# A change to a kernel

A Trainium2 kernel in raw Bass. Each change is traced through the code before it is run; then its result is given, and at the end why.

## The inputs

From the reference program:

~~~python
D_MODEL = 1024
BATCH = 1
SEQ = 512
DEPTH = 1
N_MEM = 256
A_HEADS = 8
HEAD_DIM = 64
A_WIDTH = A_HEADS * HEAD_DIM
IDX_HEADS = 4
IDX_DIM = 64
TOPK_MAX = 256
Q_BLOCK = 128
B_GROUPS = 8
B_WIDTH = D_MODEL - A_WIDTH
CONV_B_WIDTH = 31
MIX_WIDTH = A_WIDTH + B_WIDTH
ROPE_THETA = 500000.0
ROT_DIM = HEAD_DIM // 4
CROSS_HEADS = 4
CROSS_HEAD_DIM = D_MODEL // CROSS_HEADS
D_FF = 2816
FFN_CONV_WIDTH = 3
EPS = 1e-6
IN_SPLITS = (A_WIDTH, HEAD_DIM, HEAD_DIM, IDX_HEADS * IDX_DIM, IDX_DIM, IDX_HEADS, 2 * B_WIDTH)
IN_COLS = sum(IN_SPLITS)
CHUNK = 64
MIX_WIDTH_2 = D_MODEL
LRU_WIDTH = MIX_WIDTH_2 // 2
ATT_WIDTH = MIX_WIDTH_2 - LRU_WIDTH
LRU_BLOCKS = 8
LRU_BLOCK_W = LRU_WIDTH // LRU_BLOCKS
CONV_W = 4
LRU_C = 8.0
ATT_HEADS = 8
ATT_HEAD_DIM = ATT_WIDTH // ATT_HEADS
D_FF_2 = -(-8 * D_MODEL // (3 * 256)) * 256
IN_COLS_2 = 2 * LRU_WIDTH + 3 * ATT_WIDTH
_drawn_inputs = setup_inputs
def setup_inputs(seed=0):
    out = dict(first_inputs(seed))
    for name, value in second_inputs(seed + 1).items():
        if name != "x":
            out[name + "_2"] = value
    return out
def setup_inputs(seed=0):
    import zlib
    import numpy as np
    out = dict(_drawn_inputs(seed))
    spreads = {}
    factors = {'norm_mix_g': 2.844,
     'ln_b_g': 3.506,
     'ln_b_b': 3.075,
     'norm_cross_g': 8.0,
     'norm_mem_g': 8.0,
     'norm_ffn_g': 3.397,
     'ffn_conv_b': 4.715,
     'b_rg_2': 50.956,
     'b_ig_2': 27.656}
    for name, (base, spread) in spreads.items():
        noise = np.random.default_rng([zlib.crc32(name.encode()), seed]).standard_normal(out[name].shape)
        drawn = base * np.exp(spread * noise) if base else spread * noise
        out[name] = __import__('jax').numpy.asarray(drawn.astype(out[name].dtype))
    for name, factor in factors.items():
        out[name] = (out[name] * factor).astype(out[name].dtype)
    return out
~~~

## The kernel

This version passes the check below. Parts that the changes do not touch are left out, as marked.

~~~python
import numpy as np
import concourse.bass as bass
from concourse import mybir
from contextlib import ExitStack
F32 = mybir.dt.float32
F32R = mybir.dt.float32r
I32 = mybir.dt.int32
ALU = mybir.AluOpType
ACT = mybir.ActivationFunctionType
P = 128
T = 512
QB = T // P
D = 1024
KB = D // P
F = 2816
FB = F // P
FH = FB // 2
HALF = 64
A_HEADS = 8
IDX_HEADS = 4
TOPK = 128
MB = 256 // P
X_HEADS = 4
X_KB = 256 // P
TAPS = 31
TAPS_FFN = 3
TAPS_LRU = 4
EPS = 1e-6
NEG = -1e30
CHOSEN = -3e38
ROUND = 1.5 * 2.0 ** 23
TWO_PI = (6.28125, 0.0019350051879882812, 3.0199159819567e-07)
GEMMS = (("in", 16), ("kc", 8), ("vc", 8), ("out", 8), ("qc", 8), ("oc", 8), ("ffn", 2 * FB),
         ("down", 16), ("in2", 20), ("out2", 8), ("ffn2", 2 * FB), ("down2", 16))
CHUNK, TILE = {}, {}
_c = _t = 0
for _name, _n in GEMMS:
    CHUNK[_name], TILE[_name] = _c, _t
    _c += _n
    _t += _n // 2 if _name.startswith("down") or _name == "vc" else 2 * _n if _name == "out2" else _n
CHUNKS, TILES = _c, _t
PARAMS = (("g_mix", KB), ("g_cross", KB), ("g_mem", KB), ("g_ffn", KB), ("g_final", KB),
# ... lines 43 to 46 left out
PCOL = {}
# ... lines 48 to 51 left out
PCOLS = _p
class Steps:
    def __init__(self, eng, sem):
        self.eng, self.sem, self.at = eng, sem, 0
    def step(self, ins):
        ins.then_inc(self.sem, 1)
        self.at = self.at + 1
    def settle(self, lag=0):
        self.eng.wait_ge(self.sem, self.at - lag)
    def then(self, ins):
        self.step(ins)
        self.settle()
    def run(self, first, end, each, body):
        start = self.at
        with self.eng.Fori(first, end) as i:
            self.at = start + (i - first) * each
            body(i)
        self.at = start + (end - first) * each
def build(nc, w8, w11, x, mem, positions, params, blockdiag, out):
    ctx = ExitStack()
    with ctx:
        def sb(name, shape, dt=F32, where=ctx):
            return where.enter_context(nc.sbuf_tensor(name, shape, dt))
        def sem(name):
            return ctx.enter_context(nc.semaphore(name))
# ... lines 77 to 91 left out
        row_factor = sb("row_factor", [P, T])
        square = sb("square", [P, T])
        square_sum = sb("square_sum", [P, T])
        def col(name, n=0, width=1):
            c = PCOL[name]
            return par[:, c + n:c + n + width]
        def dcol(name, n):
            return par[:, bass.ds(PCOL[name] + n, 1)]
# ... lines 100 to 157 left out
        xprob = sb("xprob", [P, 3, MB * P], where=s2)
        xprobT = sb("xprobT", [P, 2, MB, T], where=s2)
        zeros = sb("zeros", [P, MB * P], where=s2)
        s2.close()
        s12.close()
        s3 = ExitStack()
        h_high = sb("h_high", [P, FB, T], F32R, s3)
        h_low = sb("h_low", [P, FB, T], F32R, s3)
        gated = sb("gated", [P, 528], where=s3)
        work = sb("work", [P, 2, T], where=s3)
        y_tok = sb("y_tok", [P, QB, D], where=s3)
        s3.close()
        s4 = ExitStack()
        y_high = sb("y_high", [P, KB, T], F32R, s4)
        y_low = sb("y_low", [P, KB, T], F32R, s4)
        lru_weights = sb("lru_weights", [P, 2, 4, P], where=s4)
        lru_gate = sb("lru_gate", [P, 4, T], where=s4)
        q2 = sb("q2", [P, 4, T], where=s4)
        k2 = sb("k2", [P, 4, T], where=s4)
        vT2 = sb("vT2", [P, T], where=s4)
        v2 = sb("v2", [P, QB, A_HEADS, P], where=s4)
        xc = sb("xc", [P, 4, T], where=s4)
        gates = sb("gates", [P, 2, T], where=s4)
        inverse_sum = sb("inverse_sum", [P, 4, T], where=s4)
        out_factor = sb("out_factor", [P, T], where=s4)
        stay = sb("stay", [P, 2, T], where=s4)
        take = sb("take", [P, 3, T], where=s4)
        left = sb("left", [P, T], where=s4)
        takeT = sb("takeT", [P, 2, T], where=s4)
        lru_in = sb("lru_in", [P, 4, TAPS_LRU + T], where=s4)
        s4.close()
        acc = ctx.enter_context(nc.psum_tensor("acc", [P, 2, T], F32))
        aux = [ctx.enter_context(nc.psum_tensor(f"aux{i}", [P, T], F32)) for i in range(6)]
        chunk_landed = [sem("chunk_landed0"), sem("chunk_landed1")]
        weight_high = sem("weight_high")
        weight_low = sem("weight_low")
        chunk_done = sem("chunk_done")
        tile_out = [sem("tile_out0"), sem("tile_out1")]
# ... lines 196 to 279 left out
        v2_clear = sem("v2_clear")
        sticks = sem("sticks")
# ... lines 282 to 293 left out
        OP = {"x": 0, "mem": 8, "a": 16, "out": 20, "oc": 28, "wo": 36, "h": 44,
              "down": 66, "ylru": 74, "yatt": 78, "out2": 82, "h2": 90}
        SQ = {"out": 0, "wo": 8, "down": 16, "ylru": 32, "yatt": 36, "out2": 40, "down2": 48}
        RT = {"out": 0, "wo": 1, "down": 2, "ylru": 4, "yatt": 5, "out2": 6, "down2": 7}
        DSA = [(qb, h) for qb in range(QB) for h in range(A_HEADS)]
        CROSS = [(h, qb) for h in range(X_HEADS) for qb in range(QB)]
        STICK = [(p, qb, sub) for p in range(4) for qb in range(QB) for sub in range(2)]
        CONV = [(n, k) for n in range(3) for k in range(TAPS)]
        CONV_STEPS = 24
        LN_MEAN, LN_VAR, LN_OUT, LN_LOW = 26, 28, 30, 31
        OUT_FIRST = 32
        DSA_STEPS = len(DSA) + 5
        def taps_before(step):
            return min(4 * min(step, CONV_STEPS) if step < CONV_STEPS else len(CONV), len(CONV))
        def turn_step(qb):
            return min(A_HEADS * qb + 11, DSA_STEPS - 2)
        def turns_before(j):
            return sum(turn_step(qb) < j + 2 for qb in range(QB))
        def prob_bank(j):
            return aux[2 + (j + turns_before(j)) % 2]
        def turn_bank(qb):
            return aux[2 + (min(turn_step(qb) - 1, len(DSA)) + qb) % 2]
        PROBT_USES = sorted([(j + 2, 0, j) for j in range(len(DSA))]
                            + [(turn_step(qb), 1, qb) for qb in range(QB)])
        def products_before(step):
            return min(step + 1 if step <= 2 * KB else
                       2 * KB + 1 + (step - 2 * KB) * (TAPS - 2 * KB - 1) // (CONV_STEPS - 2 * KB), TAPS)
        CROSS_PLAN = [("query", 0, 0, 8), ("query", 1, 0, 4), ("factor", 0), ("query", 1, 4, 8)]
# ... lines 322 to 327 left out
        for step, piece in enumerate(((0, 0, 2), (0, 2, 4), (1, 0, 2), (1, 2, 4), (0, 4, 5), (0, 5, 6),
                                      (1, 4, 5), (1, 5, 6), ()), 12):
# ... lines 330 to 334 left out
        REC_PLAN = []
        def pieces(n):
            return [("tile", n, 2 * k, 2 * k + 2) for k in range(4)]
# ... lines 338 to 347 left out
        AFTER = {0: [("late", 2)], 1: [("hidden", 0), ("square", 0)], 2: [("late", 3)],
# ... lines 349 to 364 left out
        for step in range(24, 36):
# ... lines 366 to 370 left out
        SQUARES = [item for item in REC_PLAN if item[0] in ("square", "att_square")]
        def squares_before(*item):
            return SQ["ylru"] + SQUARES.index(item)
        SPREAD = 4
        INDEX = [(qb, h) for qb in range(1, QB) for h in range(IDX_HEADS)]
        def w8_chunk(c):
            return w8[bass.ds(c, 1)].rearrange("a p n -> (a p) n")
        def w_of(step):
            return (DSA[step][0] + 1) * P
# ... lines 380 to 382 left out
            def load(m, s, src, cols):
                sp.wait_ge(weight_low, 2 * m + s - 1)
                sp.dma_start(weights_raw[:, s, 0:cols], src).then_inc(chunk_landed[s], 16)
# ... lines 386 to 410 left out
        def _(pool):
            made = [0]
            def then(ins):
                made[0] += 1
                ins.then_inc(consts_ready, 1)
                pool.wait_ge(consts_ready, made[0])
            g = nc.gpsimd
# ... lines 418 to 436 left out
            def low(m, s, cols):
                pool.wait_ge(weight_high, 2 * m + s + 1)
                g.tensor_tensor(weights_low[:, s, 0:cols], weights_raw[:, s, 0:cols],
                                weights_high[:, s, 0:cols].bitcast(F32), ALU.subtract
                                ).then_inc(weight_low, 1)
            def lows(first, end, cols):
                with pool.Fori(first // 2, end // 2) as m:
                    for s in range(2):
                        low(m, s, cols)
            def conv_tap(k):
                pool.wait_ge(products, k + 1)
                if k > 1:
                    pool.wait_ge(last_conv_steps, k - 1)
                g.tensor_tensor(conv[:, 3], conv[:, 3], product[:, k % 2], ALU.add
                                ).then_inc(last_conv_steps, 1)
            def scale_glu(i):
                n, s = i // 2, i % 2
                pool.wait_ge(tile_out[s], TILE["in"] // 2 + 4 + n + 1)
                t = gate[:, n] if s else glu[:, n, TAPS - 1:TAPS - 1 + T]
                g.tensor_tensor(t, t, row_factor[:], ALU.mult).then_inc(glu_scaled, 1)
            glu_tile = CHUNK["in"] + 8
            lows(0, glu_tile + 2, KB * P)
            for i in range(8):
                low((glu_tile + 2 + i) // 2, i % 2, KB * P)
                scale_glu(i)
            for c in range(CHUNK["kc"] + 2, CHUNK["out"] + 2):
                low(c // 2, c % 2, KB * P)
                conv_tap(c - CHUNK["kc"] - 1)
            for k in range(CHUNK["out"] - CHUNK["kc"] + 1, TAPS):
                conv_tap(k)
            for first, end, cols in ((CHUNK["out"] + 2, CHUNK["down"], KB * P),
                                     (CHUNK["down"], CHUNK["in2"], FH * P),
                                     (CHUNK["in2"], CHUNK["in2"] + 2, KB * P)):
                lows(first, end, cols)
            pool.wait_ge(chunk_done, CHUNK["in2"])
            for b in range(QB):
                g.memset(v2[:, b], 0.0).then_inc(v2_clear, 1)
                low(CHUNK["in2"] // 2 + 1 + b // 2, b % 2, KB * P)
            for first, end, cols in ((CHUNK["in2"] + 6, CHUNK["down2"], KB * P),
                                     (CHUNK["down2"], CHUNKS, FH * P)):
                lows(first, end, cols)
        NCONST = 14
        @block.scalar
        def _(act):
            a = nc.scalar
            own = Steps(act, act_steps)
            act.dma_start(par[:, 0:PCOLS], params).then_inc(params_in, 16)
            act.dma_start(sine[:].bitcast(I32), positions.partition_broadcast(P)).then_inc(positions_in, 16)
            def high(m, s, cols=KB * P):
                act.wait_ge(chunk_landed[s], 16 * (m + 1))
                act.wait_ge(chunk_done, 2 * m + s - 1)
                a.copy(weights_high[:, s, 0:cols], weights_raw[:, s, 0:cols]).then_inc(weight_high, 1)
            def high_next(m, s, cols=KB * P):
                high(m + 1, s, cols)
            def tile_done(m, s):
                act.wait_ge(chunk_done, 2 * m + s + 1)
            def first_high(s):
                act.wait_ge(chunk_landed[s], 16)
                a.copy(weights_high[:, s, 0:KB * P], weights_raw[:, s, 0:KB * P]).then_inc(weight_high, 1)
# ... lines 496 to 504 left out
            def row_roots(first, end):
                for tt in range(first, end):
                    act.wait_ge(x_in[tt], 16)
                    own.step(a.activation(xn_tok[:, tt], x_tok[:, tt], ACT.Square,
                                          accum_out=tok_sum[:, tt:tt + 1]))
                own.settle()
                a.activation(tok_root[:, first:end], tok_sum[:, first:end], ACT.Sqrt, scale=1.0 / D,
                             bias=eps).then_inc(token_root, 1)
            def first_out(n, dst):
                high_next(n // 2, n % 2)
                tile_done(n // 2, n % 2)
                a.copy(dst, acc[:, n % 2]).then_inc(tile_out[n % 2], 1)
            first_out(0, kv[:])
            row_roots(0, QB + MB)
# ... lines 519 to 532 left out
            act.wait_ge(vwi_done, 1)
            a.copy(v_tok[:], aux[4][:].rearrange("p (b f) -> p b f", f=P)[:, :, HALF:P]).then_inc(v_out, 1)
            act.wait_ge(vwi_done, 2)
            a.mul(wi[:], aux[5][:].rearrange("p (b f) -> p b f", f=P)[:, :, HALF:HALF + IDX_HEADS],
                  IDX_HEADS ** -0.5).then_inc(v_out, 1)
            for n, (qb, h) in enumerate(INDEX):
# ... lines 539 to 542 left out
                a.activation(rel[:, n % 2, 0:(qb + 1) * P], bank[:, 0:(qb + 1) * P], ACT.Relu,
                             scale=HALF ** -0.5).then_inc(rel_ready, 1)
            act.wait_ge(angle_ready, 3)
            a.activation(sp[:, 0:4], sp[:, 0:4], ACT.Exp, scale=-1.0).then_inc(softplus_exp, 1)
            for n in range(4):
                m, s = 2 + n // 2, n % 2
                high_next(m, s)
                tile_done(m, s)
                a.copy(qT[:, n], acc[:, s]).then_inc(tile_out[s], 1)
            def glu_sigmoid(n):
                act.wait_ge(glu_scaled, 2 * n + 2)
                a.activation(gate[:, n], gate[:, n], ACT.Sigmoid).then_inc(glu_gate, 1)
            for n in range(4):
                m = 4 + n
                high_next(m, 0)
                tile_done(m, 0)
                a.copy(glu[:, n, TAPS - 1:TAPS - 1 + T], acc[:, 0]).then_inc(tile_out[0], 1)
                high_next(m, 1)
                tile_done(m, 1)
                a.copy(gate[:, n], acc[:, 1]).then_inc(tile_out[1], 1)
                if n:
                    glu_sigmoid(n - 1)
            glu_sigmoid(3)
            def kc_tile(n):
                m, s = CHUNK["kc"] // 2 + n // 2, n % 2
                high_next(m, s)
                a.copy(kcT[:, n], acc[:, s, 0:MB * P]).then_inc(tile_out[s], 1)
            def vc_tile(n):
                m, s = CHUNK["vc"] // 2 + n // 2, n % 2
                high_next(m, s)
                if n % 4 == 3:
                    for b in range(MB):
                        act.wait_ge(chunk_done, CHUNK["vc"] + n + 1)
                        a.copy(vc[:, b, n // 4 * T:(n // 4 + 1) * T], acc[:, b]).then_inc(tile_out[b], 1)
            def conv_product(k):
                src, weight = glu[:, 3, k:k + T], col("conv_w", 3 * TAPS + k)
                if k == 0:
                    act.wait_ge(glu_ready, 1)
                    ins = a.activation(conv[:, 3], src, ACT.Identity, scale=weight, bias=col("conv_b", 3))
                else:
                    if k >= 3:
                        act.wait_ge(last_conv_steps, k - 2)
                    ins = a.activation(product[:, k % 2], src, ACT.Copy, scale=weight)
                ins.then_inc(products, 1)
            conv_product(0)
            for step in range(DSA_STEPS):
# ... lines 589 to 631 left out
            def take_root(rt, bank, width):
                act.wait_ge(sums_ready, rt + 1)
                a.activation(tok_root[:, 0:QB], bank[:, 0:QB], ACT.Sqrt, scale=1.0 / width, bias=eps
                             ).then_inc(root_ready, 1)
            def residual_tile(m, s, n, sq, op, gain, dst):
                act.wait_ge(tile_out[s], m + 1)
                if sq is not None:
                    act.wait_ge(summed, sq + n)
                    a.activation(square[:], residual[:, bass.ds(n, 1)], ACT.Square
                                 ).then_inc(squared, 1)
                a.activation(dst[:, bass.ds(n, 1)], residual[:, bass.ds(n, 1)], ACT.Copy,
                             scale=dcol(gain, n)).then_inc(operand_high, 1)
            def residual_gemm(name, sq, op, gain, dst):
                first = CHUNK[name] // 2
                tile = TILE[name] // 2
                with act.Fori(0, KB // 2) as i:
                    for s in range(2):
                        high_next(first + i, s)
                        residual_tile(tile + i, s, 2 * i + s, sq, op, gain, dst)
# ... lines 651 to 681 left out
            residual_gemm("oc", SQ["wo"], OP["wo"], "g_ffn", a_high)
            def ffn(name, dst, last_cols, rt, base_):
                def pair(m, n, first=False, cols=KB * P):
                    high_next(m, 0, cols)
                    if first:
                        take_root(rt, aux[0], D)
                    if name == "ffn":
                        act.wait_ge(gate_ready, n + 1)
                    else:
                        act.wait_ge(tile_out[0], TILE[name] // 2 + n + 1)
                    a.activation(work[:, 0], work[:, 0], ACT.Silu).then_inc(silu_ready, 1)
                    high_next(m, 1, cols)
                    act.wait_ge(hidden_ready, base_ + n + 1)
                    a.copy(dst[:, bass.ds(n, 1)], work[:, bass.ds(1, 1)]).then_inc(operand_high, 1)
                base = CHUNK[name] // 2
                pair(base, 0, first=True)
# ... lines 698 to 701 left out
            def down_tile(m, t, s, n, next_cols):
                high(m + 1, 0, next_cols)
                high(m + 1, 1, next_cols)
                act.wait_ge(tile_out[s], t + 1)
                act.wait_ge(summed, SQ["down"] + 2 * n)
                a.activation(square[:], residual[:, bass.ds(n, 1)], ACT.Square).then_inc(squared, 1)
                a.activation(work[:, bass.ds(0, 1)], residual[:, bass.ds(n, 1)], ACT.Square,
                             scale=dcol("g_final", n)).then_inc(squared, 1)
                a.activation(a_high[:, bass.ds(n, 1)], residual[:, bass.ds(n, 1)], ACT.Copy,
                             scale=both_gains[:, bass.ds(n, 1)]).then_inc(operand_high, 1)
# ... lines 712 to 725 left out
            def gelu(n):
                act.wait_ge(tile_out[n % 2], t0 + 2 + n // 2 + 1)
                a.activation(lru_gate[:, n], lru_gate[:, n], ACT.Gelu_apprx_tanh).then_inc(gelu_ready, 1)
            def squares(src, n, before_, count, sem_):
                act.wait_ge(sem_, count)
                act.wait_ge(summed, before_)
                a.activation(square[:], src[:, n], ACT.Square).then_inc(squared, 1)
            def high_parts(src, block0):
                for n in range(4):
                    act.wait_ge(y_scaled, block0 + n + 1)
                    a.copy(y_high[:, block0 + n], src[:, n]).then_inc(operand_high, 1)
            def stick_step(step):
                if step % 8 == 3 and step > 3:
                    p = step // 8 - 1
                    act.wait_ge(stick_heads, 8 * (p + 1))
                    a.copy(q2[:, p], aux[4][:]).then_inc(att_out, 1)
                if step < len(STICK):
                    p, qb, sub = STICK[step]
                    w = (qb + 1) * P
                    act.wait_ge(sticks, step + 1)
                    if step >= 3:
                        act.wait_ge(takenT, step - 2)
                    a.activation(take[:, step % 3, 0:w], aux[sub][:, 0:w], ACT.Sigmoid,
                                 scale=HALF ** -0.5).then_inc(breaks, 1)
                    if step >= 2:
                        act.wait_ge(taken, step - 1)
                    a.activation(stay[:, step % 2, 0:w], aux[sub][:, 0:w], ACT.Sigmoid,
                                 scale=-HALF ** -0.5).then_inc(breaks, 1)
                j = step - 2
                if 0 <= j < len(STICK):
# ... lines 756 to 760 left out
            for what, *n in REC_PLAN:
# ... lines 762 to 764 left out
                    if n[2] == KB and j >= 2:
                        high_next(c0 + j // 2, j % 2)
                elif what == "half":
                    if n[1] == 1 and n[3] == 4:
                        high_next(CHUNK["out2"] // 2 + j // 2, j % 2)
                elif what == "gate":
                    r = n[1]
                    act.wait_ge(lgates_done, 2 * j + r + 1)
                    if j:
                        act.wait_ge((tanh_ready, gated_in)[r], j)
                    a.activation(gates[:, r], aux[2 + (2 * j + r) % 4][:], ACT.Sigmoid,
                                 bias=col(("b_rg", "b_ig")[r], j)).then_inc(lgates_ready, 1)
                    if r == 0:
                        act.wait_ge(lgates_ready, 2 * j + 1)
                        a.activation(body, gates[:, 0], ACT.Tanh, scale=decay[:, j:j + 1]
                                     ).then_inc(tanh_ready, 1)
                elif what == "turn":
                    act.wait_ge(vT2_done, j + 1)
                    act.wait_ge(v2_clear, QB)
                    blocks = aux[5][:].rearrange("p (b f) -> p b f", f=P)
                    for sub in range(2):
                        a.copy(v2[:, :, 2 * j + sub, sub * HALF:(sub + 1) * HALF],
                               blocks[:, :, sub * HALF:(sub + 1) * HALF]).then_inc(v2_out, 1)
                elif what == "root":
                    act.wait_ge(tanh_ready, j + 1)
                    act.wait_ge(tanh_used, j + 1)
                    a.activation(body, body, ACT.Sqrt).then_inc(lroot_ready, 1)
                elif what == "square":
                    squares(lru_gate, j, squares_before(what, j), j + 1, y_lru_done)
                elif what == "gelu":
                    gelu(j)
                elif what == "step":
                    stick_step(j)
                elif what == "lru_sum":
                    take_root(RT["ylru"], aux[5], 4 * P)
                elif what == "lru_low":
                    high_parts(lru_gate, 0)
# ... lines 802 to 813 left out
            def back(n):
                act.wait_ge(outT_done, n + 1)
                a.copy(y_tok[:, :, n * P:(n + 1) * P],
                       aux[2 + n % 2][:].rearrange("p (b f) -> p b f", f=P)).then_inc(outT_out, 1)
# ... lines 818 to 839 left out
        def _(dve):
            v = nc.vector
            own = Steps(dve, dve_steps)
            def scale_rows(tt):
                dve.wait_ge(token_root, 1)
                own.then(v.reciprocal(tok_factor[:, tt:tt + 1], tok_root[:, tt:tt + 1]))
                v.tensor_scalar(xn_tok[:, tt], x_tok[:, tt], tok_factor[:, tt:tt + 1], None, ALU.mult
                                ).then_inc(token_scaled, 1)
# ... lines 848 to 875 left out
            own.then(v.tensor_tensor(sine[:], sine[:], row_factor[:], ALU.mult))
            def rope(n, t, rows, bank):
                dve.wait_ge(rotated, n + 1)
                own.step(v.tensor_tensor(t, t, cosine[0:rows], ALU.mult))
                own.then(v.tensor_tensor(turned[0:rows], bank[0:rows], sine[0:rows], ALU.mult))
                v.tensor_tensor(t, t, turned[0:rows], ALU.add).then_inc(roped, 1)
                dve.wait_ge(roped, n + 1)
            rope(0, kv[0:HALF], HALF, aux[2])
            rope(1, kiwi[0:HALF], HALF, aux[3])
            for t in (kv, kiwi):
                v.tensor_tensor(t[HALF:P], t[HALF:P], row_factor[HALF:P], ALU.mult).then_inc(kv_scaled, 1)
            for tt in (4, 5):
                scale_rows(tt)
# ... lines 889 to 896 left out
            for n, (qb, h) in enumerate(INDEX):
# ... lines 898 to 900 left out
                if h == 0:
                    v.tensor_scalar(dst, src, weight, None, ALU.mult).then_inc(rel_used, 1)
                else:
                    v.scalar_tensor_tensor(dst, src, weight, dst, ALU.mult, ALU.add
# ... lines 905 to 924 left out
            def conv_tap(i):
                n, k = CONV[i]
                src, weight = glu[:, n, k:k + T], col("conv_w", n * TAPS + k)
                if k == 0:
                    ins = v.tensor_scalar(aux[5][:], src, weight, col("conv_b", n), ALU.mult, ALU.add)
                else:
                    dve.wait_ge(conv_steps, i)
                    dst = conv[:, n] if k == TAPS - 1 else aux[5][:]
                    ins = v.scalar_tensor_tensor(dst, src, weight, aux[5][:], ALU.mult, ALU.add)
                ins.then_inc(conv_steps, 1)
            def glu_product(n):
                dve.wait_ge(glu_gate, n + 1)
                body = glu[:, n, TAPS - 1:TAPS - 1 + T]
                own.then(v.tensor_tensor(body, body, gate[:, n], ALU.mult))
# ... lines 939 to 943 left out
            for step in range(DSA_STEPS):
# ... lines 945 to 985 left out
                if step == LN_OUT:
                    dve.wait_ge(centred, 4)
                    dve.wait_ge(ln_spread, 1)
                    for n in range(4):
                        v.tensor_tensor(conv[:, n], conv[:, n], acc[:, 1], ALU.mult).then_inc(ln_scaled, 1)
                if step in (LN_LOW, LN_LOW + 1):
                    for n in (0, 1) if step == LN_LOW else (2, 3):
# ... lines 993 to 995 left out
            def token_factor(rt):
                dve.wait_ge(root_ready, rt + 1)
                v.reciprocal(tok_factor[:, 0:QB], tok_root[:, 0:QB]).then_inc(factor_ready, 1)
            def new_factor(rt):
                token_factor(rt)
                dve.wait_ge(factor_spread, rt + 1)
                own.then(v.tensor_copy(row_factor[:], aux[0][:]))
            def add_residual(s, n, t):
                v.tensor_tensor(residual[:, bass.ds(n, 1)].rearrange("p a n -> p (a n)"), acc[:, s],
                                residual[:, bass.ds(n, 1)].rearrange("p a n -> p (a n)"), ALU.add
                                ).then_inc(tile_out[s], 1)
                dve.wait_ge(tile_out[s], t + 1)
            def residual_tile(c, t, s, n):
                dve.wait_ge(chunk_done, c)
                add_residual(s, n, t)
            def at(x, n):
                return x[:, bass.ds(n, 1)].rearrange("p a n -> p (a n)")
            def add_squares(count, total_, squares):
                dve.wait_ge(squared, count)
                v.tensor_tensor(total_, total_, squares, ALU.add).then_inc(summed, 1)
            def low_part(dst, src_high, n, gain, count):
                dve.wait_ge(operand_high, count)
                v.scalar_tensor_tensor(at(dst, n), at(residual, n), gain, at(src_high, n).bitcast(F32),
                                       ALU.mult, ALU.subtract).then_inc(operand_low, 1)
            def residual_gemm(name, sq, op, gain, dst_high, dst_low):
                own.then(v.memset(square_sum[:], 0.0))
                def body(i):
                    for s in range(2):
                        n = 2 * i + s
                        residual_tile(CHUNK[name] + n + 1, TILE[name] // 2 + i, s, n)
                        add_squares(sq + n + 1, square_sum[:], square[:])
                        low_part(dst_low, dst_high, n, dcol(gain, n), op + n + 1)
                        dve.wait_ge(summed, sq + n + 1)
                own.run(0, KB // 2, 0, body)
# ... lines 1030 to 1054 left out
            for what, n, *span in CROSS_PLAN:
                if what == "query" and span[1] == KB:
                    dve.wait_ge(chunk_done, CHUNK["qc"] + n + 1)
                    v.tensor_tensor(qcT[:, n], acc[:, n % 2], row_factor[:], ALU.mult
                                    ).then_inc(tile_out[n % 2], 1)
# ... lines 1060 to 1062 left out
            def ffn(name, dst_high, dst_low, op, base, taps):
                def pair(i):
                    t = TILE[name] // 2 + i
                    dve.wait_ge(chunk_done, CHUNK[name] + 2 * i + 1)
                    dst = gated[:, TAPS_FFN - 1:TAPS_FFN - 1 + T] if taps else work[:, 0]
                    ins = v.tensor_tensor(dst, acc[:, 0], row_factor[:], ALU.mult)
                    ins.then_inc(tile_out[0], 1)
                    if taps:
                        dve.wait_ge(tile_out[0], t + 1)
# ... lines 1072 to 1076 left out
                        v.scalar_tensor_tensor(work[:, 0], gated[:, 0:T], dcol("fconv_w", c), work[:, 0],
                                               ALU.mult, ALU.add).then_inc(gate_ready, 1)
                    dve.wait_ge(chunk_done, CHUNK[name] + 2 * i + 2)
                    v.tensor_tensor(work[:, 1], acc[:, 1], row_factor[:], ALU.mult).then_inc(tile_out[1], 1)
                    dve.wait_ge(tile_out[1], t + 1)
                    dve.wait_ge(silu_ready, base + i + 1)
# ... lines 1083 to 1107 left out
            def down(i):
                for s in range(2):
                    n = 2 * i + s
                    residual_tile(CHUNK["down"] + 2 * n + 2, TILE["down"] // 2 + i, s, n)
                    add_squares(SQ["down"] + 2 * n + 1, square_sum[:], square[:])
                    add_squares(SQ["down"] + 2 * n + 2, work[:, 1], work[:, 0])
                    low_part(a_low, a_high, n, both_gains[:, bass.ds(n, 1)], OP["down"] + n + 1)
                    dve.wait_ge(summed, SQ["down"] + 2 * n + 2)
            own.run(0, KB // 2, 0, down)
            dve.wait_ge(root_ready, RT["down"] + 1)
            v.reciprocal(first_factor, tok_root[:, 0:QB]).then_inc(factor_ready, 1)
            dve.wait_ge(factor_ready, RT["down"] + 1)
            dve.wait_ge(sums_ready, RT["down"] + 2)
            own.then(v.tensor_tensor(scaled_sum, aux[1][:, 0:QB], first_factor, ALU.mult))
            v.tensor_tensor(scaled_sum, scaled_sum, first_factor, ALU.mult).then_inc(rescaled, 1)
            dve.wait_ge(root_ready, RT["down"] + 2)
            own.then(v.reciprocal(tok_factor[:, 0:QB], tok_root[:, 0:QB]))
            v.tensor_tensor(tok_factor[:, 0:QB], tok_factor[:, 0:QB], first_factor, ALU.mult
                            ).then_inc(factor_ready, 1)
            dve.wait_ge(factor_spread, RT["down"] + 2)
            own.step(v.tensor_copy(row_factor[:], aux[0][:]))
            own.step(v.tensor_copy(out_factor[:], aux[1][:]))
            own.then(v.memset(square_sum[:], 0.0))
            own.step(v.memset(lru_in[:, :, 0:TAPS_LRU - 1], 0.0))
            def out_of(n, dst):
                dve.wait_ge(chunk_done, CHUNK["in2"] + n + 1)
                v.tensor_tensor(dst, acc[:, n % 2], row_factor[:], ALU.mult).then_inc(tile_out[n % 2], 1)
                dve.wait_ge(tile_out[n % 2], TILE["in2"] // 2 + n // 2 + 1)
            dve.wait_ge(blockdiag_in, 16)
            def scale_parts(rt, src, gain):
                dve.wait_ge(factor_spread, rt + 1)
                for n in range(4):
                    v.scalar_tensor_tensor(src[:, n], src[:, n], col(gain, n), aux[5][:], ALU.mult, ALU.mult
                                           ).then_inc(y_scaled, 1)
            def low_parts(src, op, block0):
                for n in range(4):
                    dve.wait_ge(operand_high, op + n + 1)
                    v.tensor_tensor(y_low[:, block0 + n], src[:, n], y_high[:, block0 + n].bitcast(F32),
                                    ALU.subtract).then_inc(operand_low, 1)
            def stick_step(step):
                if step >= len(STICK):
                    return
                p, qb, sub = STICK[step]
                w = (qb + 1) * P
                i, to = step % 2, step % 3
                dve.wait_ge(breaks, 2 * step + 2)
                if step:
# ... lines 1155 to 1159 left out
            for what, *n in REC_PLAN:
                j = n[0] if n else 0
                body = lru_in[:, j % 4, TAPS_LRU - 1:TAPS_LRU - 1 + T]
                if what == "conv":
                    for k in range(TAPS_LRU - 1, -1, -1):
                        src, weight = lru_in[:, j, k:k + T], col("lconv_w", j * TAPS_LRU + k)
                        if k == TAPS_LRU - 1:
                            own.then(v.tensor_scalar(xc[:, j], src, weight, col("lconv_b", j), ALU.mult,
                                                     ALU.add))
                        elif k:
                            own.then(v.scalar_tensor_tensor(xc[:, j], src, weight, xc[:, j], ALU.mult,
                                                            ALU.add))
                        else:
                            v.scalar_tensor_tensor(xc[:, j], src, weight, xc[:, j], ALU.mult, ALU.add
                                                   ).then_inc(lconv_ready, 1)
                elif what == "tile" and n[2] == KB:
                    p, kind = (j - 8) // 3, (j - 8) % 3
                    if j < 8:
                        dst = lru_in[:, j, TAPS_LRU - 1:TAPS_LRU - 1 + T] if j < 4 else lru_gate[:, j - 4]
                    else:
                        dst = (vT2[:], q2[:, p], k2[:, p])[kind]
                    if j >= 8 and kind == 0 and p:
                        dve.wait_ge(vT2_done, p)
                    out_of(j, dst)
                elif what == "half" and n[3] == 4:
                    if n[1]:
                        dve.wait_ge(chunk_done, CHUNK["out2"] + j + 1)
                    else:
                        dve.wait_ge(half_done, j + 1)
                    add_residual(n[1], 2 * j + n[1], TILE["out2"] // 2 + j)
                elif what == "before":
                    dve.wait_ge(tanh_ready, j + 1)
                    v.tensor_scalar(inverse_sum[:, j], body, 1.0, None, ALU.add).then_inc(tanh_used, 1)
                    dve.wait_ge(lgates_ready, 2 * j + 2)
                    v.tensor_tensor(xc[:, j], gates[:, 1], xc[:, j], ALU.mult).then_inc(gated_in, 1)
                elif what == "inverse":
                    dve.wait_ge(tanh_used, j + 1)
                    own.then(v.reciprocal(inverse_sum[:, j], inverse_sum[:, j]))
                elif what == "late":
                    dve.wait_ge(lroot_ready, j + 1)
                    dve.wait_ge(gated_in, j + 1)
                    own.then(v.scalar_tensor_tensor(body, body, 2.0, inverse_sum[:, j], ALU.mult, ALU.mult))
# ... lines 1202 to 1250 left out
            for n in range(KB):
                if n % 2:
                    dve.wait_ge(chunk_done, CHUNK["out2"] + 4 + n // 2 + 1)
                else:
                    dve.wait_ge(half_done, 4 + n // 2 + 1)
# ... lines 1256 to 1273 left out
        def _(pe):
            t_ = nc.tensor
            A = (a_high, a_low)
            B = (b_high, b_low)
            M = (m_high, m_low)
            O = (o_high, o_low)
            Y = (y_high, y_low)
            H = (h_high, h_low)
            def chunk(m, s, blocks, bank, operand, k0=0, start=True, stop=True, ready=None, cols=T,
                      before_block=None, first=0, opens=0, closes=None):
                pe.wait_ge(weight_low, 2 * m + s + 1)
# ... lines 1285 to 1297 left out
                if blocks == closes + 1:
                    last.then_inc(chunk_done, 1)
            def free(bank, t):
                pe.wait_ge(tile_out[bank], t)
            def gemm_pair(name, i, operand, cols=T):
                m, t = CHUNK[name] // 2 + i, TILE[name] // 2 + i
                for s in range(2):
                    free(s, t)
                    chunk(m, s, KB, s, operand, cols=cols)
            def gemm(name, pairs, operand, ready=None, sums=None, spreads=None, cols=T):
                m, t = CHUNK[name] // 2, TILE[name] // 2
                free(0, t)
# ... lines 1310 to 1320 left out
            def gemm_rest(name, pairs, operand):
                with pe.Fori(1, pairs) as i:
                    gemm_pair(name, i, operand)
            def first_tile(name, n, operand, ready, k, end):
                if k == 0:
                    free(n, TILE[name] // 2)
                chunk(CHUNK[name] // 2, n, end, n, operand, ready=ready, first=k)
            def sum_features(count, src, bank):
                pe.wait_ge(summed, count)
                for tt in range(QB):
                    last = t_.matmul(bank[:, tt:tt + 1], src[:, tt * P:(tt + 1) * P],
                                     ones[:, 0:1], start=True, stop=True)
                last.then_inc(sums_ready, 1)
            def spread(factor, bank):
                for tt in range(QB):
                    last = t_.matmul(bank[:, tt * P:(tt + 1) * P],
                                     factor[:, tt:tt + 1].broadcast_to([P, P]), ident[:],
                                     start=True, stop=True)
                return last
            def spread_factor(rt, bank):
                pe.wait_ge(factor_ready, rt + 1)
                spread(tok_factor, bank).then_inc(factor_spread, 1)
            pe.wait_ge(consts_ready, NCONST)
            def turn_x(k):
                if k >= 6:
                    pe.wait_ge(operand_low, k - 5)
                    pe.wait_ge(residual_in, k - 5)
                for tt in range(QB):
                    if k == 0:
                        pe.wait_ge(x_in[tt], 16)
                    last = t_.transpose(aux[k % 6][:, tt * P:(tt + 1) * P],
                                        x_tok[:, tt, k * P:(k + 1) * P], ident[:])
                last.then_inc(xT_done, 1)
            for k in range(3):
                turn_x(k)
            def in_tile(n):
                m, s = n // 2, n % 2
                if m:
                    free(s, m)
                chunk(m, s, KB, s, A, ready=0 if n == 0 else None,
                      before_block=(lambda k: turn_x(k + 3) if k + 3 < KB else None) if n == 0 else None)
            def rotation(src, rows, bank):
                t_.matmul(bank[0:rows], rotate[0:rows, 0:rows], src, start=True, stop=True
                          ).then_inc(rotated, 1)
# ... lines 1365 to 1434 left out
            def bank_free(j, is_turn):
                at = PROBT_USES.index((turn_step(j), 1, j) if is_turn else (j + 2, 0, j))
                if at >= 2:
                    _, turned_, before_ = PROBT_USES[at - 2]
                    if turned_:
                        pe.wait_ge(operand_low, OP["a"] + before_ + 1)
                    else:
                        pe.wait_ge(probT_ready, before_ + 1)
            pe.wait_ge(roped, 8)
            for step in range(DSA_STEPS):
# ... lines 1445 to 1504 left out
                if step == LN_VAR + 1:
                    pe.wait_ge(ln_factor, 1)
                    spread(tok_factor, acc[:, 1]).then_inc(ln_spread, 1)
            pe.wait_ge(operand_low, OP["out"])
            for s in range(2):
# ... lines 1510 to 1560 left out
            gemm("ffn", FB, A, OP["wo"],
                 sums=lambda: sum_features(SQ["wo"] + KB, square_sum[:], aux[0]),
                 spreads=lambda: spread_factor(RT["wo"], aux[0]))
            def down(name, n, t, s, ready=None, between=None):
                m = CHUNK[name] // 2 + n
                free(s, t)
                for half in range(2):
                    chunk(m, half, FH, s, H, k0=half * FH, start=half == 0, stop=half == 1,
                          ready=None if ready is None else ready + half * FH)
                    if between and half == 0:
                        between()
            def down_gemm(name, ready, after=None):
                for s in range(2):
                    down(name, s, TILE[name] // 2, s, ready=ready if s == 0 else None)
                with pe.Fori(1, KB // 2) as i:
                    for s in range(2):
                        down(name, 2 * i + s, TILE[name] // 2 + i, s)
            down_gemm("down", OP["h"])
            def two_sums():
                sum_features(SQ["down"] + 2 * KB, square_sum[:], aux[0])
                sum_features(SQ["down"] + 2 * KB, work[:, 1], aux[1])
            def two_factors():
                pe.wait_ge(factor_ready, RT["down"] + 2)
                spread(first_factor, aux[1]).then_inc(factor_spread, 1)
                spread(tok_factor, aux[0]).then_inc(factor_spread, 1)
            gemm("in2", 1, A, OP["down"], sums=two_sums, spreads=two_factors)
            def in2_tile(n, k, end):
                m, s = CHUNK["in2"] // 2 + n // 2, n % 2
                if k == 0:
                    free(s, TILE["in2"] // 2 + n // 2)
                chunk(m, s, end, s, A, first=k)
            def out2_half(kind, c, t, k0, end):
                q = CHUNK["out2"] + 4 * kind + c
                if k0 == 0:
                    free(t, TILE["out2"] // 2 + 4 * kind + c)
                pe.wait_ge(weight_low, q + 1)
                for k in range(k0, end):
                    pe.wait_ge(operand_low, OP[("ylru", "yatt")[kind]] + k + 1)
                    wide = slice((4 * t + k) * P, (4 * t + k + 1) * P)
                    for n, (w, x_) in enumerate(((weights_high, y_high), (weights_high, y_low),
                                                 (weights_low, y_high))):
                        last = t_.matmul(acc[:, t], w[:, q % 2, wide], x_[:, 4 * kind + k],
                                         start=k == 0 and n == 0, stop=k == 3 and n == 2)
                if end == 4:
                    last.then_inc(chunk_done if t else half_done, 1)
            pe.wait_ge(blockdiag_in, 16)
            def stick_step(step):
                if step < len(STICK):
                    p, qb, sub = STICK[step]
                    if step % 8 == 0:
                        pe.wait_ge(v2_out, 2 * (p + 1))
                        for n in (9 + 3 * p, 10 + 3 * p):
                            pe.wait_ge(tile_out[n % 2], TILE["in2"] // 2 + n // 2 + 1)
                    if step >= 2:
                        pe.wait_ge(breaks, 2 * (step - 1))
                    w, rows = (qb + 1) * P, slice(sub * HALF, (sub + 1) * HALF)
                    t_.matmul(aux[sub][:, 0:w], q2[rows, p, qb * P:(qb + 1) * P], k2[rows, p, 0:w],
                              start=True, stop=False)
                    t_.matmul(aux[sub][:, w - P:w], ident[:], strict[:], start=False, stop=True
                              ).then_inc(sticks, 1)
                j = step - 2
                if 0 <= j < len(STICK):
                    pe.wait_ge(taken, j + 1)
                    if j >= 2:
                        pe.wait_ge(takenT_ready, j - 1)
                    for b in range(STICK[j][1] + 1):
                        last = t_.transpose(aux[2 + j % 2][:, b * P:(b + 1) * P],
                                            take[:, j % 3, b * P:(b + 1) * P], ident[:])
                    last.then_inc(takenT, 1)
                j = step - 3
                if 0 <= j < len(STICK):
                    p, qb, sub = STICK[j]
                    pe.wait_ge(takenT_ready, j + 1)
                    if p and j % 8 == 0:
                        pe.wait_ge(att_out, p)
# ... lines 1636 to 1693 left out
            def turn_out(n):
                pe.wait_ge(out_scaled, n + 1)
                if n >= 2:
                    pe.wait_ge(outT_out, n - 1)
                for b in range(QB):
                    last = t_.transpose(aux[2 + n % 2][:, b * P:(b + 1) * P],
                                        work[:, n % 2, b * P:(b + 1) * P], ident[:])
                last.then_inc(outT_done, 1)
# ... lines 1702 to 1710 left out
def _column_blocks(w, starts, width=P):
    rows = w.shape[0] // P
    cut = np.stack([w[:, s:s + width] for s in starts])
    return cut.reshape(len(starts), rows, P, width).transpose(0, 2, 1, 3).reshape(len(starts), P, -1)
def _row_pairs(w):
    cut = w.reshape(4, 2, P, 2, T)
    return cut.transpose(3, 0, 2, 1, 4).reshape(8, P, -1)
def _columns(v):
    v = v.reshape(-1, v.shape[-1] // P, P)
    return v.transpose(2, 1, 0).reshape(P, -1)
def kernel(**a):
# ... lines 1722 to 1737 left out
        both = np.stack([_column_blocks(gate, every), _column_blocks(up, every)], 1)
# ... lines 1739 to 1771 left out
    aps = [nc.dram_tensor(k, v.shape, mybir.dt.from_np(v.dtype), kind="ExternalInput").ap()
           for k, v in arrays.items()]
    out = nc.dram_tensor("out", (T, D), F32, kind="ExternalOutput").ap()
# ... lines 1775 to 1778 left out
~~~

## The check

Each version is built for the chip and then run in the instruction-level simulator with its race detector on. The run must end, and the outputs must be finite and agree with the reference within bounds. A version can fail by a data race, a semaphore race, a deadlock, NaN or inf, wrong values, a read of memory that it has not written, or a refusal by the build. The simulator fills memory that was never written with NaN and refuses most reads of bytes that still belong to an earlier tile.

## Change 1, to the kernel above

~~~diff
--- before.py
+++ after.py
@@ -173,7 +173,7 @@
         lru_weights = sb("lru_weights", [P, 2, 4, P], where=s4)
         lru_gate = sb("lru_gate", [P, 4, T], where=s4)
         q2 = sb("q2", [P, 4, T], where=s4)
-        k2 = sb("k2", [P, 4, T], where=s4)
+        k2 = sb("k2", [P, 2, 2, T], where=s4)
         vT2 = sb("vT2", [P, T], where=s4)
         v2 = sb("v2", [P, QB, A_HEADS, P], where=s4)
         xc = sb("xc", [P, 4, T], where=s4)
@@ -469,6 +469,7 @@
                                      (CHUNK["in2"], CHUNK["in2"] + 2, KB * P)):
                 lows(first, end, cols)
             pool.wait_ge(chunk_done, CHUNK["in2"])
+            g.memset(k2[:], 0.0).then_inc(v2_clear, 1)
             for b in range(QB):
                 g.memset(v2[:, b], 0.0).then_inc(v2_clear, 1)
                 low(CHUNK["in2"] // 2 + 1 + b // 2, b % 2, KB * P)
@@ -780,7 +781,7 @@
                                      ).then_inc(tanh_ready, 1)
                 elif what == "turn":
                     act.wait_ge(vT2_done, j + 1)
-                    act.wait_ge(v2_clear, QB)
+                    act.wait_ge(v2_clear, 1 + QB)
                     blocks = aux[5][:].rearrange("p (b f) -> p b f", f=P)
                     for sub in range(2):
                         a.copy(v2[:, :, 2 * j + sub, sub * HALF:(sub + 1) * HALF],
@@ -1133,6 +1134,21 @@
                 dve.wait_ge(chunk_done, CHUNK["in2"] + n + 1)
                 v.tensor_tensor(dst, acc[:, n % 2], row_factor[:], ALU.mult).then_inc(tile_out[n % 2], 1)
                 dve.wait_ge(tile_out[n % 2], TILE["in2"] // 2 + n // 2 + 1)
+            def keys_out(n, p):
+                if p == 0:
+                    dve.wait_ge(v2_clear, 1)
+                dve.wait_ge(chunk_done, CHUNK["in2"] + n + 1)
+                if p >= 2:
+                    dve.wait_ge(sticks, 8 * (p - 1))
+                for sub in range(2):
+                    rows = slice(sub * HALF, (sub + 1) * HALF)
+                    ins = v.tensor_tensor(k2[rows, p % 2, sub], acc[rows, n % 2], row_factor[rows], ALU.mult)
+                    if sub:
+                        ins.then_inc(tile_out[n % 2], 1)
+                    else:
+                        own.step(ins)
+                own.settle()
+                dve.wait_ge(tile_out[n % 2], TILE["in2"] // 2 + n // 2 + 1)
             dve.wait_ge(blockdiag_in, 16)
             def scale_parts(rt, src, gain):
                 dve.wait_ge(factor_spread, rt + 1)
@@ -1177,10 +1193,13 @@
                     if j < 8:
                         dst = lru_in[:, j, TAPS_LRU - 1:TAPS_LRU - 1 + T] if j < 4 else lru_gate[:, j - 4]
                     else:
-                        dst = (vT2[:], q2[:, p], k2[:, p])[kind]
+                        dst = (vT2[:], q2[:, p], None)[kind]
                     if j >= 8 and kind == 0 and p:
                         dve.wait_ge(vT2_done, p)
-                    out_of(j, dst)
+                    if j < 8 or kind < 2:
+                        out_of(j, dst)
+                    else:
+                        keys_out(j, p)
                 elif what == "half" and n[3] == 4:
                     if n[1]:
                         dve.wait_ge(chunk_done, CHUNK["out2"] + j + 1)
@@ -1613,8 +1632,8 @@
                             pe.wait_ge(tile_out[n % 2], TILE["in2"] // 2 + n // 2 + 1)
                     if step >= 2:
                         pe.wait_ge(breaks, 2 * (step - 1))
-                    w, rows = (qb + 1) * P, slice(sub * HALF, (sub + 1) * HALF)
-                    t_.matmul(aux[sub][:, 0:w], q2[rows, p, qb * P:(qb + 1) * P], k2[rows, p, 0:w],
+                    w = (qb + 1) * P
+                    t_.matmul(aux[sub][:, 0:w], q2[:, p, qb * P:(qb + 1) * P], k2[:, p % 2, sub, 0:w],
                               start=True, stop=False)
                     t_.matmul(aux[sub][:, w - P:w], ident[:], strict[:], start=False, stop=True
                               ).then_inc(sticks, 1)
~~~

### Trace

1. Hunks in order.
 - `k2` becomes `[P, 2, 2, T]` (slot, head half, token), from `[P, 4, T]`.
 - Pool: `g.memset(k2[:], 0.0)` with `v2_clear` +1, ahead of the four `v2` memsets.
 - ScalarE "turn": the wait on `v2_clear` goes from 4 to 5.
 - VectorE: new `keys_out(n, p)`, touching `acc[.., n % 2]`, `row_factor`, `k2`, `chunk_done`, `sticks`, `v2_clear`, `tile_out` and `dve_steps`.
 - VectorE "tile": kind 2 goes to `keys_out`; kinds 0 and 1 stay on `out_of`.
 - TensorE `stick_step`: the score matmul contracts over 128 rows, moving operand `k2[:, p % 2, sub, 0:w]`, stationary operand `q2[:, p, ...]`.

2. Space. The old `k2` has 4*512*4 = 8192 bytes per partition, the new one 2*2*512*4 = 8192. Every later s4 address is unchanged.

3. What does the memset overwrite? In s4, `k2` begins after 16 + 16 + 4 + 8 + 8 = 52 KiB and ends at 60 KiB. s3 starts at the same base: `h_high` fills 0..44 KiB and `h_low` 44..88 KiB, so the memset lands inside `h_low`. The last readers of `h_low` before s4 are the "down" matmuls. Pool stands behind `pool.wait_ge(chunk_done, CHUNK["in2"])`, which counts every "down" chunk, and the Trainium skill says matmuls complete in program order. VectorE's writes of `h_low` precede those matmuls through `operand_low`. The bytes are dead when the memset starts.

4. Could that wait hold Pool for ever? Pool has already done the lows for `in2` and `in2 + 1`, and all "down" lows, before it. TensorE therefore needs nothing further from Pool to reach the count `CHUNK["in2"]`. The following `low` calls merely come one memset later. A GpSimd fp32 memset of SBUF is legal.

5. `v2_clear` counts: `k2` gives 1, `v2` blocks give 2, 3, 4, 5. `act.wait_ge(v2_clear, 1 + QB)` needs 5, which is all of them. `dve.wait_ge(v2_clear, 1)` is meant for `k2`. Could `v2[:, 0]` supply that 1? Each Q7 core finishes its share of one instruction before the next, and an instruction completes only when all eight cores are done. The `k2` memset therefore completes no later than the first `v2` memset, and the `k2` increment is the first. ScalarE's threshold moved with the new increment.

6. `keys_out` operands, for n = 10, p = 0: sub 0 writes `k2[0:64, 0, 0]` from `acc[0:64, 0]` and `row_factor[0:64]`; sub 1 writes `k2[64:128, 0, 1]` from the upper rows. Each is 64 by 512. There is one PSUM input and one SBUF input, fp32, and all operands start on the same partition, 0 or 64. This is legal, with no pair of SBUF inputs in different quadrants. The two writes do not overlap.

7. Sub 0 increments only `dve_steps`, while TensorE waits only on `tile_out`. Is the first half published? The `tile_out` increment is attached to the second instruction. VectorE's queue is strict FIFO in the Trainium skill, and both instructions stream the same length through one pipeline, so the second's completion lies behind the first's reads and writes. The printed code's counts, such as `y_scaled` reaching `block0 + n + 1`, rest on the same completion order within VectorE. `own.settle()` then adds a wait for VectorE itself. TensorE may reuse `acc[:, 0]` after `tile_out` without meeting the sub 0 read.

8. `tile_out` balance: one increment per key tile, as `out_of` gave. For n = 10, 13, 16, 19 the banks are 0, 1, 0, 1, with thresholds `TILE["in2"] // 2` + 6, 7, 9, 10. These equal what `stick_step` and `free` expect.

9. Slot reuse. p = 0 fills slot 0 and p = 1 fills slot 1, both fresh. p = 2 rewrites slot 0 after `dve.wait_ge(sticks, 8)`, which covers steps 0..7, exactly the readers of p = 0. p = 3 rewrites slot 1 after `sticks` 16, covering steps 8..15. The `sticks` increment sits on the second matmul of a step, which completes after the one that reads `k2`. Only TensorE increments `sticks`. The slots carry no stale read.

10. Can the new `sticks` wait close a cycle? VectorE at tile 16 needs TensorE past step 7; at tile 19 it needs step 15. Step 7 needs `breaks` 12, that is ScalarE through step 5, whose `taken` waits need VectorE through its early steps. If the plan places the last piece of tile 16 after step 7 and of tile 19 after step 15, all of this precedes the wait on every engine. If tiles run further ahead, VectorE stops before the stick steps that TensorE needs. The lines of `REC_PLAN` that decide this are left out. The visible `range(24, 36)` starts where p = 3 starts, which suits tiles spread over steps 0..23 but does not prove it.

11. The widened contraction. For sub 0 the moving operand has key rows 0..63 and zeros in 64..127, so the other head's `q2` rows contribute zero, provided they are finite. `q2[:, p]` is written on all 128 partitions by `out_of`, and tile 9 + 3p is awaited at `step % 8 == 0`. The zero halves are never written again: later p values write the same rows and sub of a slot. The value is the old 64-row product. Zeros reach TensorE in order through memset, `v2_clear`, VectorE, `tile_out`.

12. ScalarE overwrites `q2[:, p]` with `aux[4]` after `stick_heads` 8(p + 1). That follows all eight score steps of p, so reading the other 64 rows meets no overwrite. The score group keeps `start=True`, then the `ident`/`strict` matmul with `stop=True`, in bank `aux[sub]`; no bank changes engine.

13. Weighing: memory, counts, operand rules and arithmetic close on printed lines. The riskiest access is the rewrite of a `k2` slot for p = 2 and 3, closed by `dve.wait_ge(sticks, 8 * (p - 1))`. Its only open side is a deadlock if the unseen plan runs key tiles more than one group ahead. The forecast is a pass, with that deadlock as the remaining risk.

Verdict before the run: it passes the check (chance of passing: 82 in 100).

### Result

The version passed the check. It also gave the right result on a Trainium2 chip.

## Why change 1 passed

A near version failed with a data race:

~~~text
RaceCondition: Serialization hazard (Pool instruction with Q7 core 4 writing SBUF partitions 64-79 then Pool instruction with Q7 core 0 writing SBUF partitions 64-79): the earlier instruction is Pool instruction #180 and engine Pool is only synchronized with Pool instructions through #178 when the current instruction issues; two Q7 cores both reading, or both writing, the same 16 SBUF partitions at the same time can corrupt data and hang the Pool engine (seen on trn2 hardware). Make the Pool engine wait for the earlier instruction's completion before it issues the current one.
Earlier instruction:
[cut]
~~~

From that version to this one:

~~~diff
--- before.py
+++ after.py
@@ -470,7 +470,5 @@
                 lows(first, end, cols)
             pool.wait_ge(chunk_done, CHUNK["in2"])
-            for sub in range(2):
-                other = slice((1 - sub) * HALF, (2 - sub) * HALF)
-                g.memset(k2[other, :, sub], 0.0).then_inc(v2_clear, 1)
+            g.memset(k2[:], 0.0).then_inc(v2_clear, 1)
             for b in range(QB):
                 g.memset(v2[:, b], 0.0).then_inc(v2_clear, 1)
@@ -784,5 +782,5 @@
                 elif what == "turn":
                     act.wait_ge(vT2_done, j + 1)
-                    act.wait_ge(v2_clear, 2 + QB)
+                    act.wait_ge(v2_clear, 1 + QB)
                     blocks = aux[5][:].rearrange("p (b f) -> p b f", f=P)
                     for sub in range(2):
@@ -1138,4 +1136,6 @@
                 dve.wait_ge(tile_out[n % 2], TILE["in2"] // 2 + n // 2 + 1)
             def keys_out(n, p):
+                if p == 0:
+                    dve.wait_ge(v2_clear, 1)
                 dve.wait_ge(chunk_done, CHUNK["in2"] + n + 1)
                 if p >= 2:
~~~

The easiest place to break is Pool's clearing of `k2`, right after `lows(...)` for `CHUNK["in2"]`. No completion wait on that `low` stands between: `pool.wait_ge(chunk_done, CHUNK["in2"])` covers only earlier chunks.

The near version cleared halves. For `sub` 0, `k2[other, :, sub]` starts at partition 64, so core 0 serves partitions 64-79, which core 4 serves in an instruction that starts at partition 0. The message names exactly those cores. The earlier instruction #180 is likely the last `low`, which covers all 128 partitions of `weights_low`. The tensors differ, but the partitions coincide, and that is the hazard. The deciding rule comes from the message; the skill page adds that consecutive Pool instructions do not synchronize the cores.

`g.memset(k2[:], 0.0)` starts at partition 0, like `low` and the `v2` memsets. The same core serves the same partitions each time, in order.

The full memset now also covers the halves that hold keys. `if p == 0: dve.wait_ge(v2_clear, 1)` orders the first key writes after it; the next increment belongs to a `v2` memset, which completes later. The version without that wait was not run.

Slot reuse is held by `dve.wait_ge(sticks, 8 * (p - 1))`, thresholds 8 and 16. The chip run gave the right result.

The trace in hindsight. The forecast was right. Steps 5, 9 and 11 carried it: the first `v2_clear` increment is the `k2` memset, `sticks` 8 and 16 cover steps 0..7 and 8..15, and the zeros reach TensorE through `tile_out`. Step 4 called the memset legal without comparing its start partition with its Pool neighbours, so the hazard that the near version shows went unexamined. Step 7 has a further ground on the chip: the second half starts in another quadrant, so the Vector page's model holds it until the first has finished. Step 10 rested on left-out `REC_PLAN` lines; the passing run settles that no deadlock arises.

To carry over. When a Pool instruction is added on a partition slice, compare its start partition with the neighbouring Pool instructions, even on other tensors: a different start can give the same 16 partitions to another Q7 core, and where both instructions read, or both write, those partitions, the later one needs a completion wait or an explicit drain before it.
